# A change to a kernel

A Trainium2 kernel in raw Bass. Each change is traced through the code before it is run; then its result is given, and at the end why.

## The inputs

From the reference program:

~~~python
D_MODEL = 1024
BATCH = 1
SEQ = 1024
DEPTH = 1
DEC_BATCH = 8
DEC_SEQ = 1
PAST_LEN = 8192
PAGE_SIZE = 128
GLA_HEADS = 4
GLA_DK = 64
GLA_DV = 128
GLA_LOWRANK = 16
GLA_TAU = 16.0
GLA_CHUNK = 64
GLA_QK = GLA_HEADS * GLA_DK
GLA_V = GLA_HEADS * GLA_DV
ML_HEADS = 4
ML_D = 128
ML_CHUNK = 64
ML_W = ML_HEADS * ML_D
S5_GROUP = 16
S5_GROUPS = 32
S5_P = 64
S5_WIDTH = S5_GROUP * S5_GROUPS
MEM_LEN = 256
X_HEADS = 4
X_DH = D_MODEL // X_HEADS
D_FF = 2816
CONV_W = 3
EPS = 1e-6
NEG_BIG = -1e30
IN_SPLIT_SIZES = (GLA_QK, GLA_QK, GLA_V, GLA_V, GLA_LOWRANK,
                  ML_W, ML_W, ML_W, ML_W, ML_HEADS, ML_HEADS,
                  S5_WIDTH, D_MODEL, D_MODEL, D_MODEL)
W_IN_COLS = sum(IN_SPLIT_SIZES)
kernel_name = 'hybrid_gla_mlstm_s5_decoder_step'
~~~

The reference program's inputs, by name, type and shape:

~~~text
x_prompt: float32 [1, 1024, 1024]
x_sample: float32 [8, 1, 1024]
mem_prompt: float32 [1, 256, 1024]
cache_mem_k: float32 [1, 8, 256, 4, 256]
cache_mem_v: float32 [1, 8, 256, 4, 256]
state_gla: float32 [1, 8, 4, 64, 128]
state_mlstm_c: float32 [1, 8, 4, 128, 128]
state_mlstm_n: float32 [1, 8, 4, 128]
state_mlstm_m: float32 [1, 8, 4]
state_s5_re: float32 [1, 8, 32, 64]
state_s5_im: float32 [1, 8, 32, 64]
state_ffn_conv: float32 [1, 8, 2, 5632]
norm_mix: float32 [1, 1024]
w_in: float32 [1, 1024, 7192]
w_gla_alpha: float32 [1, 16, 256]
b_gla_alpha: float32 [1, 256]
gla_head_norm: float32 [1, 512]
b_mlstm_i: float32 [1, 4]
b_mlstm_f: float32 [1, 4]
mlstm_head_norm: float32 [1, 512]
s5_lam_re: float32 [1, 32, 64]
s5_lam_im: float32 [1, 32, 64]
s5_log_dt: float32 [1, 32]
s5_b_re: float32 [1, 32, 64, 16]
s5_b_im: float32 [1, 32, 64, 16]
s5_c_re: float32 [1, 32, 16, 64]
s5_c_im: float32 [1, 32, 16, 64]
s5_d: float32 [1, 512]
s5_w_glu: float32 [1, 512, 512]
w_branch_a: float32 [1, 512, 1024]
w_branch_b: float32 [1, 512, 1024]
w_branch_c: float32 [1, 512, 1024]
w_out: float32 [1, 1024, 1024]
norm_cross: float32 [1, 1024]
norm_mem: float32 [1, 1024]
w_cq: float32 [1, 1024, 1024]
w_ck: float32 [1, 1024, 1024]
w_cv: float32 [1, 1024, 1024]
w_co: float32 [1, 1024, 1024]
norm_ffn: float32 [1, 1024]
w_ffn_up: float32 [1, 1024, 5632]
ffn_conv_w: float32 [1, 3, 5632]
ffn_conv_b: float32 [1, 5632]
w_ffn_down: float32 [1, 2816, 1024]
norm_final: float32 [1024]
~~~

## The kernel

This version passes the check below. Parts that the changes do not touch are left out, as marked.

~~~python
import concourse.bass as bass
from concourse import mybir
from contextlib import ExitStack
import math
import numpy as np
F32 = mybir.dt.float32
F32R = mybir.dt.float32r
U8 = mybir.dt.uint8
ACT = mybir.ActivationFunctionType
ALU = mybir.AluOpType
AX = mybir.AxisListType
D = 1024
T = 1024
B = 8
N = T + B
TG, NTG = 344, 3
KT = D // 128
# ... lines 18 to 20 left out
MEM = 256
EPS = 1e-6
NEG = -1.0e30
LEVELS = 8
# ... lines 25 to 34 stand in the diff
SL_CQ, SL_CO = SL_OUT + 8, SL_OUT + 16
SL_FFN = SL_OUT + 24
N_SLABS = SL_FFN + 6 * (NF // 2)
G_SPECIAL, G_SU = 10, 11
# ... lines 39 to 45 left out
BASE = 16512
O_XH = BASE
O_XL = O_XH + KT * N * 4
O_WRAW = O_XL + KT * N * 4
O_WH = O_WRAW + 8192
O_WL = O_WH + 8192
O_WPL = O_WL + 8192
O_TMP = O_WPL + N * 4
O_RB = O_TMP + 2 * N * 4
O_GT = O_RB + N * 4
O_ROWS = O_GT + N * 4
O_CST = O_ROWS + N * 4
# ... lines 58 to 72 stand in the diff
    def __init__(self, eng, sem):
        self.eng, self.sem, self.n = eng, sem, 0
        self.i, self.per = None, 0
    def enter(self, i, per):
        self.i, self.per, self.first = i, per, self.n
# ... lines 78 to 80 left out
    def link(self, ins):
        self.n = self.n + 1
        ins.then_inc(self.sem, 1)
        self.eng.wait_ge(self.sem, self.n if self.i is None else self.i * self.per + self.n)
        return ins
def counts(*steps):
    return lambda name, times: (times - 1) * len(steps) + steps.index(name) + 1
def program(nc, I, O):
    ctx = ExitStack()
    with ctx:
        def sem(name):
            return ctx.enter_context(nc.semaphore(name))
        def at(name, shape, off, dt=F32):
            return nc.alloc_sbuf_tensor_at(name, shape, dt, offset=off)
        ctx.enter_context(nc.sbuf_tensor("fence", [128, (229344 - BASE) // 4], F32))
        ps = ctx.enter_context(nc.psum_tensor("ps", [128, 8, 512], F32))
        XH = at("XH", [128, KT, N], O_XH, F32R)
        XL = at("XL", [128, KT, N], O_XL, F32R)
        WRAW = at("WRAW", [128, 2, 8, 128], O_WRAW)
        WH = at("WH", [128, 2, 8, 128], O_WH, F32R)
        WL = at("WL", [128, 2, 8, 128], O_WL, F32R)
        STAGE2 = at("STAGE2", [128, N], O_WPL)
        TMP = at("TMP", [128, 2, N], O_TMP)
        RB = at("RB", [128, N], O_RB)
# ... lines 105 to 112 left out
        CF = cst("CF", [128, 4, 128])
        IDENT, MASKNEG, ONES = (CF[:, k, :] for k in (0, 2, 3))
        LVL = cst("LVL", [128, LEVELS, 128], U8, 1)
        SC = cst("SC", [128, 64])
        GAIN = SC[:, 0:40].rearrange("p (a b) -> p a b", b=8)
        BALPHA, GLAN, MLN, S5D = SC[:, 40:42], SC[:, 42:46], SC[:, 46:50], SC[:, 50:54]
        SGN, EPSC, BIF, NSGN = SC[:, 54:55], SC[:, 55:56], SC[:, 56:57], SC[:, 57:58]
        WALPHA = cst("WALPHA", [16, 256])
        NRM = cst("NRM", [128, 16])
        UNIT, MASKR = cst("UNIT", [128, 128], F32R), cst("MASKR", [128, 128], F32R)
        PICK = cst("PICK", [128, 8], F32R)
        def area(name, shape, first, dt=F32):
            assert first + math.prod(shape[1:]) <= ARENA, (name, first + math.prod(shape[1:]), ARENA)
            return at(name, shape, O_ARENA + 4 * first, dt)
        def acc(slot):
            return ps[:, 3 * slot:3 * slot + 3, 0:TG]
        def t3(ap):
            return ap.rearrange("p (a b) -> p a b", b=TG)
        def two(k):
            return ps[:, k:k + 2, :].rearrange("p a (c i) -> p (a c) i", i=128)
        consts_in = sem("consts_in")
        w_loaded = [sem("w_loaded0"), sem("w_loaded1")]
        w_hi, w_lo = sem("w_hi"), sem("w_lo")
        acc_ready, acc_free = sem("acc_ready"), [sem("acc_free0"), sem("acc_free1")]
        sq_ready, norm_dve, norm_pe, norm_act = sem("sq_ready"), sem("norm_dve"), sem("norm_pe"), sem("norm_act")
        norm_tail, norm_rb = sem("norm_tail"), sem("norm_rb")
        xn_ready, xh_ready, xl_ready = sem("xn_ready"), sem("xh_ready"), sem("xl_ready")
        act_step, dve_step = sem("act_step"), sem("dve_step")
        block = ctx.enter_context(nc.Block())
        def evacuated(eng, groups):
            eng.wait_ge(acc_free[0], (groups + 1) // 2)
            eng.wait_ge(acc_free[1], groups // 2)
        def sp_weights(sp):
            def slab(j):
                if j >= 2:
# ... lines 148 to 158 stand in the diff
                    g = FILL_SLAB.index(j - 4)
                    sp.wait_ge(fl_free, g + 1)
                    sp.dma_start(I["spill"][g], staged(g)).then_inc(fl_stored, 16)
                slab(j)
                if j - 4 in FILL_SLAB:
# ... lines 164 to 171 stand in the diff
                    sp.wait_ge(w_lo, i * 2 + s + first - 1)
                    src = I["wslabs"][bass.ds(i * 2 + s + first, 1)].rearrange("a p k m -> (a p) k m")
                    sp.dma_start(WRAW[:, (s + 1) % 2], src).then_inc(w_loaded[(s + 1) % 2], 16)
        def act_hi(act, n, slot, loaded, done):
            act.wait_ge(w_loaded[slot], loaded)
            if done is not None:
                act.wait_ge(acc_ready, done)
            nc.scalar.activation(WH[:, slot], WRAW[:, slot], ACT.Copy).then_inc(w_hi, 1)
        def dve_lo(dve, n, slot):
            dve.wait_ge(w_hi, n + 1)
            nc.vector.tensor_tensor(WL[:, slot], WRAW[:, slot], WH[:, slot].bitcast(F32),
                                    ALU.subtract).then_inc(w_lo, 1)
        def split_step(pe, out, slot, xh, xl, w, k, nk):
            for t in range(len(out)):
                pe.matmul(out[t], WH[:, slot, w, :], xh(k, t), start=(k == 0), stop=False)
                pe.matmul(out[t], WH[:, slot, w, :], xl(k, t), start=False, stop=False)
            for t in range(len(out)):
                last = pe.matmul(out[t], WL[:, slot, w, :], xh(k, t), start=False, stop=(k == nk - 1))
            return last
        def split_product(pe, out, slot, xh, xl, k0, nk, step=1):
            for k in range(nk):
                last = split_step(pe, out, slot, xh, xl, k0 + k * step, k, nk)
            return last
        def xh_cols(k, t):
            return XH[:, k, t * TG:(t + 1) * TG]
        def xl_cols(k, t):
            return XL[:, k, t * TG:(t + 1) * TG]
        def banks(slot):
# ... lines 200 to 217 stand in the diff
            return range((filled(point) - FILL[FILL_AT[point]][1]) // KT, filled(point) // KT)
        def act_fill(act, point):
            for g in groups_in(point):
                n = FILL_SLAB[g]
# ... lines 222 to 228 stand in the diff
                dve_lo(dve, FILL_SLAB[g] + 2, FILL_SLAB[g] % 2)
        def pe_project(pe, n0, g0, count, xh=None, xl=None):
            xh, xl = xh or xh_cols, xl or xl_cols
# ... lines 232 to 241 left out
        def act_project(act, n0, g0, count, dst, z0, scale=1.0):
# ... lines 243 to 255 left out
        def dve_project(dve, n0, count):
            if count > 1:
                with dve.Fori(0, count // 2) as i:
                    for s in range(2):
                        dve_lo(dve, i * 2 + (n0 + s + 2), (n0 + s) % 2)
            if count % 2:
                dve_lo(dve, n0 + count + 1, (n0 + count - 1) % 2)
        def pe_start(pe, n0, g0, ks, xl):
            for s in range(2):
                n, g = n0 + s, g0 + s
                pe.wait_ge(w_lo, n + 1)
                pe.wait_ge(acc_free[g % 2], g // 2)
                for k in range(KT):
                    if s == 0:
# ... lines 270 to 291 stand in the diff
                act.wait_ge(norm_dve, done)
            nc.scalar.activation(TMP[:, slot, 0:width], tile, ACT.Square).then_inc(sq_ready, 1)
        def dve_sum(dve, count, first, slot, width, before):
            dve.wait_ge(sq_ready, count + 1)
            if first:
                nc.vector.tensor_copy(SS[:, 0:width], TMP[:, slot, 0:width]).then_inc(norm_dve, 1)
            else:
# ... lines 299 to 334 stand in the diff
            cols = 2 if width == MEM else 9
            dve.wait_ge(norm_act, 2 * k + 1)
            st.link(nc.vector.reciprocal(NRM[:, 0:cols], NRM[:, 0:cols]))
            if width == N:
                st.link(nc.vector.tensor_scalar(SS[:, T:N], IDENT[:, 120:128], NRM[:, 8:9], None, ALU.mult))
            c = min(width, T) // 128
            nc.vector.tensor_tensor(SS[:, 0:c * 128].rearrange("p (c i) -> p c i", i=128),
# ... lines 342 to 472 stand in the diff
        def nxt(name, shape):
# ... lines 474 to 476 left out
        SPAR = nxt("SPAR", [128, 3, 32])
        USS = at("USS", [8, 8, 8, 16], O_ARENA + 4 * pos[0])
        SB, SCC = nxt("SB", [128, 2, 32, 16]), nxt("SCC", [128, 2, 32, 16])
        H0 = nxt("H0", [128, 2, 32, 8])
# ... lines 481 to 493 left out
        GK = nxt("GK", [128, 128])
        US, HN = nxt("US", [128, 8, 8]), nxt("HN", [128, 8, 8])
        SOUT, USS2 = nxt("SOUT", [128, 32, 9]), nxt("USS2", [8, 128])
        STAGE = nxt("STAGE", [128, N])
# ... lines 498 to 505 stand in the diff
        s5_zero = sem("s5_zero")
# ... lines 507 to 511 left out
        W = lambda k: W32[:, k, :] if k < 17 else WP[:, k - 17, :]
        def pool_s5_prepare(pool, st):
# ... lines 514 to 520 stand in the diff
            L(nc.gpsimd.tensor_scalar(W(7), W(6), 1.0 / (2 * math.pi), 12582912.0, M, AD))
# ... lines 522 to 526 left out
            for c in (c1, c2, c3):
                L(nc.gpsimd.tensor_scalar(W(8), W(7), -c, None, M))
# ... lines 529 to 536 stand in the diff
            tt(PW[:, 1, :, 1], W(1), W(2), M)
# ... lines 538 to 549 left out
            lr, li = SPAR[:, 0, :], SPAR[:, 1, :]
            L(nc.gpsimd.tensor_scalar(W(13), ar, -1.0, None, AD))
# ... lines 552 to 558 stand in the diff
            tt(W(15), W(11), W(14), M)
            tt(W(11), ai, lr, M)
# ... lines 561 to 566 stand in the diff
            fr = W(15).unsqueeze(2).to_broadcast([128, 32, 16])
            fi = W(16).unsqueeze(2).to_broadcast([128, 32, 16])
# ... lines 569 to 628 left out
        def pool_s5(pool, st):
            pool.wait_ge(xl_ready, 2 * KT)
            for q in range(1, 4):
# ... lines 632 to 642 stand in the diff
                    act.wait_ge(s5_pe, s5_at("yt", q))
# ... lines 644 to 647 left out
# ... lines 648 to 654 stand in the diff
                act_fill(act, f"s{q}a")
# ... lines 656 to 694 left out
        def dve_s5(dve, st):
            L = st.link
            tt = lambda o_, a, b_, op: L(nc.vector.tensor_tensor(o_, a, b_, op))
# ... lines 698 to 704 stand in the diff
                dve_fill(dve, f"s{q}a")
# ... lines 706 to 753 left out
# ... lines 754 to 760 stand in the diff
                    last = pe.transpose(ps[:, 3 + j // 4, (j % 4) * 128:(j % 4) * 128 + 128], su[:, j, :], IDENT)
# ... lines 762 to 817 left out
                pe.transpose(ps[:, 7, 0:8], USS2[:, :], IDENT[0:8, 0:8]).then_inc(s5_pe, 1)
        SUH, SUL = area("SUH", [128, 4, N], 4 * N, F32R), area("SUL", [128, 4, N], 8 * N, F32R)
        glu_in, glu_sig, glu_out, yc_stored = sem("glu_in"), sem("glu_sig"), sem("glu_out"), sem("yc_stored")
        glu_hi, glu_lo = sem("glu_hi"), sem("glu_lo")
        def pe_glu(pe):
            pe.wait_ge(fl_free, 8)
            def step(m, k):
                return split_step(pe, banks((GR_GLU + m) % 2), (SL_GLU + m // 2) % 2,
                                  lambda k, t: SUH[:, k, t * TG:(t + 1) * TG],
                                  lambda k, t: SUL[:, k, t * TG:(t + 1) * TG], 4 * (m % 2) + k, k, 4)
            pe.wait_ge(w_lo, SL_GLU + 1)
# ... lines 829 to 841 left out
            def hi(q):
                nc.scalar.activation(SUH[:, q, :], SUT[:, q, :], ACT.Copy).then_inc(glu_hi, 1)
# ... lines 844 to 866 left out
        def dve_glu(dve):
            dve.wait_ge(glu_in, 4)
            for m in range(4):
                dve.wait_ge(glu_sig, m + 1)
                dve.sem_inc(acc_free[(GR_GLU + m) % 2], 1)
                nc.vector.tensor_tensor(SUT[:, m, :], SUT[:, m, :], TMP[:, m % 2, :], ALU.mult).then_inc(glu_out, 1)
                if m % 2:
# ... lines 874 to 885 stand in the diff
# ... lines 886 to 900 left out
        MQ = area("MQ", [128, 4 * N], 0)
        MK = area("MKV", [128, 8 * N], 4 * N)
        MQT = MQ[:, :].rearrange("p (h n) -> p h n", n=N)
        MKT = MK[:, 0:4 * N].rearrange("p (h n) -> p h n", n=N)
# ... lines 905 to 915 left out
        BCOL = nxt("BCOL", [128, NCH, 4])
# ... lines 917 to 931 left out
        mq_in, mk_in = sem("mq_in"), sem("mk_in")
# ... lines 933 to 943 left out
        def pool_mlstm(pool):
            for h in range(4):
# ... lines 946 to 948 left out
                pool.dma_start(CS[:, :, :], I["c0"][h]).then_inc(ml_cs_in, 16)
                pool.wait_ge(ml_dve, ml_did("cn", h + 1))
# ... lines 951 to 961 stand in the diff
            act.wait_ge(ml_x, 1)
            st.link(nc.scalar.activation(R[3][:, :], R[3][:, :], ACT.Exp, scale=-1.0))
            nc.scalar.activation(R[3][:, :], R[3][:, :], ACT.Ln, bias=1.0).then_inc(ml_l1, 1)
# ... lines 965 to 1214 left out
        GVT = area("GV", [128, 4, N], 4 * N)
        GQT, GKT = area("GQ", [128, 2, N], 8 * N), area("GK", [128, 2, N], 10 * N)
# ... lines 1217 to 1230 left out
        gl_in = sem("gl_in")
# ... lines 1232 to 1340 left out
        def dve_gla(dve, st):
# ... lines 1342 to 1362 left out
            for hp in range(2):
# ... lines 1364 to 1392 left out
                for c in range(NCH):
                    for h2 in range(2):
                        pr = slice(64 * h2, 64 * h2 + 64)
                        col = (c % 2) * 256 + 128 * h2
                        ins = nc.vector.scalar_tensor_tensor(out=SZ[pr, c + 1, h2, :], in0=SZ[pr, c, h2, :],
# ... lines 1398 to 1433 left out
                dve_fill(dve, f"g{hp}o")
                if hp == 0:
# ... lines 1436 to 1443 stand in the diff
                                     start=True, stop=True)
# ... lines 1445 to 1523 left out
        YLA, MG = area("YLA", [128, 4, N], 4 * N, F32R), area("MG", [128, KT, N], 12 * N)
        YHB, YLB = at("YHB", [128, 4, N], O_XH, F32R), at("YLB", [128, 4, N], O_XL, F32R)
        RAWB = at("RAWB", [128, 4, N], O_XL)
        ZS = area("ZS", [128, 2, N], 20 * N)
# ... lines 1528 to 1530 left out
        z_in, z_sig = [sem("z_in0"), sem("z_in1")], sem("z_sig")
# ... lines 1532 to 1540 left out
        def pool_gates(pool):
            pool.wait_ge(fl_stored, 16 * FILLED)
            pool.wait_ge(gl_out, 64)
            pool.wait_ge(gl_oso, 2)
# ... lines 1545 to 1551 stand in the diff
                with pe.Fori(0, 2) as i:
# ... lines 1553 to 1634 left out
        def low(name, shape, first, dt=F32):
# ... lines 1636 to 1654 left out
        def dve_next(dve, st, n0, g0, k, ks, gain, rest=None):
# ... lines 1656 to 1794 left out
            def keys(h, dh):
                return (h * 2 + dh) * 256
# ... lines 1797 to 2177 left out
            def total(i):
                t, m = divmod(i, KT)
                dve.wait_ge(sq_ready, KT * 4 + i + 1)
                if m == 0:
                    nc.vector.tensor_copy(SS[:, third(t)], SQ[:, i % 4, :]).then_inc(norm_dve, 1)
                else:
                    dve.wait_ge(norm_dve, 36 + i)
                    nc.vector.tensor_tensor(SS[:, third(t)], SS[:, third(t)], SQ[:, i % 4, :], AD).then_inc(norm_dve, 1)
            def root_inverse(t):
                dve.wait_ge(norm_act, 8 + 3 * t + 1)
                nc.vector.reciprocal(NRM[:, 0:3], NRM[:, 0:3]).then_inc(norm_tail, 1)
# ... lines 2189 to 2236 left out
            pool_ffn(pool)
# ... lines 2238 to 2243 stand in the diff
            act_s5(act)
# ... lines 2245 to 2290 left out
def lay_out(x):
# ... lines 2292 to 2299 left out
    def slabs(w):
        return w.reshape(KT, 128, -1, 128).transpose(2, 1, 0, 3)
# ... lines 2302 to 2306 left out
    cut, pos_ = {}, 0
    for n_, s_ in zip(names, sizes):
        cut[n_] = w_in[:, pos_:pos_ + s_]
# ... lines 2310 to 2314 left out
    glu = half(f["s5_w_glu"][0])
    glu = np.stack([np.concatenate([glu[m], glu[m + 1]], 1) for m in (0, 2)])
# ... lines 2317 to 2324 left out
    for c in range(1, NF // 2):
# ... lines 2326 to 2334 stand in the diff
    cf[:, 0] = np.eye(128, dtype=np.float32)
# ... lines 2336 to 2338 left out
    lvl = z((128, LEVELS, 128), np.float32)
# ... lines 2340 to 2345 left out
    sc = z((128, 64), np.float32)
# ... lines 2347 to 2388 left out
    I = {k: nc.dram_tensor(f"in_{k}", v.shape, mybir.dt.from_np(v.dtype), kind="ExternalInput").ap()
         for k, v in arrays.items()}
    O = {k: nc.dram_tensor(f"out_{k}", s, F32, kind="ExternalOutput").ap() for k, s in _OUT.items()}
    for k in ("yb", "yc"):
        I[k] = nc.dram_tensor(f"scratch_{k}", (128, 4, N), F32, kind="Internal").ap()
    I["spill"] = nc.dram_tensor("scratch_spill", (FILLED, 128, N), F32, kind="Internal").ap()
# ... lines 2395 to 2421 left out
    I, O = tensors(nc, arrays)
# ... lines 2423 to 2425 left out
~~~

## The check

Each version is built for the chip and then run in the instruction-level simulator with its race detector on. The run must end, and the outputs must be finite and agree with the reference within bounds. A version can fail by a data race, a semaphore race, a deadlock, NaN or inf, wrong values, a read of memory that it has not written, or a refusal by the build. The simulator fills memory that was never written with NaN and refuses most reads of bytes that still belong to an earlier tile.

## Change 1, to the kernel above

~~~diff
--- before.py
+++ after.py
@@ -25,10 +25,11 @@
 SL_CK, SL_CV = 0, 8
 SL_SPECIAL = 16
 SL_SU = 17
-SL_MQ, SL_GLU, SL_MV = 21, 29, 31
-SL_GQ, SL_GKV = 35, 37
-SL_MO = 43
-SL_Z = 47
+SL_ZC = 21
+SL_MQ, SL_GLU, SL_MV = 25, 33, 35
+SL_GQ, SL_GKV = 39, 41
+SL_MO = 47
+SL_Z = 51
 SL_GR = 71
 SL_GATE = 75
 SL_OUT = SL_GATE + 12
@@ -58,15 +59,16 @@
 CST_BYTES = 6144
 O_ARENA = O_CST + CST_BYTES
 ARENA = (229344 - O_ARENA) // 4
-FILL = [(f"s{q}{p}", k) for q in range(4) for p, k in
+FILL = [("w", 4 * KT)]
+FILL += [(f"s{q}{p}", k) for q in range(4) for p, k in
         (("a", 1), ("b", 2), ("c", 5), ("d", 5), ("f", 2), ("g", 1))]
 FILL += [(f"m{h}{p}", k) for h in range(4) for p, k in
          (("a", 1), ("b", 4), ("c", 3), ("d", 3), ("e", 3), ("f", 2))]
 FILL += [(f"g{p}{c}", k) for p in range(2) for c, k in
-         (("a", 6), ("b", 1), ("c", 1), ("d", 8), *((str(l), 8) for l in range(LEVELS)), ("o", 8), ("t", 8))]
+         (("a", 6), ("b", 1), ("c", 1), ("d", 8), *((str(l), 6) for l in range(LEVELS)), ("o", 8), ("t", 8))]
 FILL_AT = {p: i for i, (p, k) in enumerate(FILL)}
-FILL_SLAB = list(range(SL_MQ, SL_MQ + 8)) + list(range(SL_GQ, SL_GQ + 8)) + list(range(SL_Z, SL_Z + 24))
-FILL_SCALE = [128.0 ** -0.5] * 4 + [1.0] * 4 + [64.0 ** -0.5] * 2 + [1.0] * 30
+FILL_SLAB = [n for first, count in ((SL_ZC, 4), (SL_MQ, 8), (SL_GQ, 8), (SL_Z, 20)) for n in range(first, first + count)]
+FILL_SCALE = [1.0] * 4 + [128.0 ** -0.5] * 4 + [1.0] * 4 + [64.0 ** -0.5] * 2 + [1.0] * 26
 FILLED = len(FILL_SLAB)
 assert sum(k for p, k in FILL) == KT * FILLED
 class Steps:
@@ -148,11 +150,12 @@
                     sp.wait_ge(w_lo, j - 1)
                 sp.dma_start(WRAW[:, j % 2], I["wslabs"][j]).then_inc(w_loaded[j % 2], 16)
             def toeplitz(q):
-                sp.wait_ge(s5_zero, 1)
+                sp.wait_ge(s5_zero, 2)
                 sp.wait_ge(s5_act, s5_out("gk", q + 1))
                 for t in range(8):
                     o_ = 16 * (7 - t)
                     sp.dma_start(TT[0:128 - o_, t, :], GK[o_:128, :]).then_inc(tt_in, 16)
+            sp.dma_start(SC[:], I["sc"]).then_inc(sc_in, 16)
             first = FILL_SLAB[-1] + 5
             for j in range(first):
                 if j - 4 in FILL_SLAB:
@@ -164,8 +167,6 @@
                     for q in range(4):
                         if FILL_SLAB.index(j - 4) + 1 == filled(f"s{q}a") // KT:
                             toeplitz(q)
-                elif j == FILL_SLAB[0] + 3:
-                    toeplitz(0)
             assert (N_SLABS - first) % 2 == 0 and first % 2 == 1
             with sp.Fori(0, (N_SLABS - first) // 2) as i:
                 for s in range(2):
@@ -200,18 +201,22 @@
             return [ps[:, 3 * slot + t, 0:TG] for t in range(NTG)]
         fl_ready, fl_free, fl_stored = sem("fl_ready"), sem("fl_free"), sem("fl_stored")
         def staged(g):
-            return (STAGE if g < 8 else STAGE2)[:, :]
+            return (STAGE if g < 12 else STAGE2)[:, :]
         def filled(point):
             return sum(k for p, k in FILL[:FILL_AT[point] + 1])
+        def fill_bank(g):
+            return (g + 1) % 2 if g < 4 else 0
         def pe_fill(pe, point):
             done = filled(point)
             for f in range(done - FILL[FILL_AT[point]][1], done):
                 g, k = divmod(f, KT)
                 if k == 0:
                     pe.wait_ge(w_lo, FILL_SLAB[g] + 1)
-                    if g:
-                        pe.wait_ge(fl_free, g)
-                last = split_step(pe, banks(0), FILL_SLAB[g] % 2, xh_cols, xl_cols, k, k, KT)
+                    if g < 2:
+                        evacuated(pe, G_SU + 3 + g)
+                    else:
+                        pe.wait_ge(fl_free, g if g >= 4 else g - 1)
+                last = split_step(pe, banks(fill_bank(g)), FILL_SLAB[g] % 2, xh_cols, xl_cols, k, k, KT)
                 if k == KT - 1:
                     last.then_inc(fl_ready, 1)
         def groups_in(point):
@@ -222,7 +227,7 @@
                 act.wait_ge(fl_ready, g + 1)
                 if g:
                     act.wait_ge(fl_stored, 16 * g)
-                nc.scalar.activation(t3(staged(g)), acc(0), ACT.Copy, scale=FILL_SCALE[g]).then_inc(fl_free, 1)
+                nc.scalar.activation(t3(staged(g)), acc(fill_bank(g)), ACT.Copy, scale=FILL_SCALE[g]).then_inc(fl_free, 1)
                 act_hi(act, n + 2, n % 2, 16 * (n // 2 + 2), None)
         def dve_fill(dve, point):
             for g in groups_in(point):
@@ -270,22 +275,17 @@
                         pe.wait_ge(xl_ready, KT * ks + k + 1)
                     last = split_step(pe, banks(g % 2), n % 2, xh_cols, xl, k, k, KT)
                 last.then_inc(acc_ready, 1)
-        def pe_first(pe, n0, g0, ks, xl=None):
-            xl = xl or xl_cols
-            pe.wait_ge(w_lo, n0 + 2)
-            pe.wait_ge(acc_free[0], (g0 + 1) // 2)
-            pe.wait_ge(acc_free[1], g0 // 2)
-            for k in range(KT):
-                pe.wait_ge(xl_ready, KT * ks + k + 1)
-                for s in range(2):
-                    slot, out = (n0 + s) % 2, banks((g0 + s) % 2)
-                    for t in range(NTG):
-                        pe.matmul(out[t], WH[:, slot, k, :], xh_cols(k, t), start=(k == 0), stop=False)
-                        pe.matmul(out[t], WH[:, slot, k, :], xl(k, t), start=False, stop=False)
-                    for t in range(NTG):
-                        last = pe.matmul(out[t], WL[:, slot, k, :], xh_cols(k, t), start=False, stop=(k == KT - 1))
-                    if k == KT - 1:
-                        last.then_inc(acc_ready, 1)
+        def pe_first(pe, n0, g0, ks):
+            order = [(s, k) for s in range(2) for k in range(2)] + [(s, k) for k in range(2, KT) for s in range(2)]
+            for s, k in order:
+                if k == 0:
+                    pe.wait_ge(w_lo, n0 + s + 1)
+                    pe.wait_ge(acc_free[(g0 + s) % 2], (g0 + s) // 2)
+                if s == 0:
+                    pe.wait_ge(xl_ready, KT * ks + k + 1)
+                last = split_step(pe, banks((g0 + s) % 2), (n0 + s) % 2, xh_cols, xl_cols, k, k, KT)
+                if k == KT - 1:
+                    last.then_inc(acc_ready, 1)
         SS = GT
         def act_square(act, done, count, tile, slot, width):
             if done is not None:
@@ -299,36 +299,8 @@
                 dve.wait_ge(norm_dve, before)
                 nc.vector.tensor_tensor(SS[:, 0:width], SS[:, 0:width], TMP[:, slot, 0:width],
                                         ALU.add).then_inc(norm_dve, 1)
-        def act_squares(act, k, src, width):
-            for kt in range(KT):
-                act_square(act, 9 * k + kt - 1 if kt >= 2 else None, KT * k + kt, src[:, kt, :], kt % 2, width)
-        def dve_sums(dve, k, width):
-            for kt in range(KT):
-                dve_sum(dve, KT * k + kt, kt == 0, kt % 2, width, 9 * k + kt)
-        def pe_norm(pe, k, width, groups):
-            pe.wait_ge(norm_dve, 9 * k + 8)
-            last_col = [] if width == MEM else [(8, N - 128)]
-            for c, first in [(c, 128 * c) for c in range(min(width, T) // 128)] + last_col:
-                last = pe.matmul(ps[:, 6, c:c + 1], SS[:, first:first + 128], ONES[:, 0:1], start=True, stop=True)
-            last.then_inc(norm_pe, 1)
-            evacuated(pe, groups)
-            pe.wait_ge(norm_dve, 9 * k + 9)
-            for t in range(-(-width // TG)):
-                c = slice(t * TG, min((t + 1) * TG, width))
-                last = pe.matmul(ps[:, t, 0:c.stop - c.start], ONES, SS[:, c], start=True, stop=True)
-            last.then_inc(norm_pe, 1)
-        def act_norm(act, k, ks, width, hi=None):
-            cols = 2 if width == MEM else 9
-            act.wait_ge(norm_pe, 2 * k + 1)
-            nc.scalar.activation(NRM[:, 0:cols], ps[:, 6, 0:cols], ACT.Sqrt, bias=EPSC,
-                                 scale=1.0 / D).then_inc(norm_act, 1)
-            act.wait_ge(norm_pe, 2 * k + 2)
-            o, p = (t3(RB[:, :]), acc(0)) if width == N else (RB[:, 0:width], ps[:, 0, 0:width])
-            nc.scalar.activation(o, p, ACT.Copy).then_inc(norm_act, 1)
-            if hi is not None:
-                act_round(act, k, hi, width)
-        def act_round(act, k, hi, width):
-            for kt in range(KT):
+        def act_round(act, k, hi, width, tiles):
+            for kt in tiles:
                 act.wait_ge(xn_ready, KT * k + kt + 1)
                 nc.scalar.activation(hi[:, kt, :], TMP[:, kt % 2, 0:width], ACT.Copy).then_inc(xh_ready, 1)
         def dve_norm_diag(dve, st, k, width):
@@ -342,131 +314,235 @@
                                     IDENT.unsqueeze(1).to_broadcast([128, c, 128]),
                                     NRM[:, 0:c].unsqueeze(2).to_broadcast([128, c, 128]), ALU.mult).then_inc(norm_dve, 1)
             dve.wait_ge(norm_act, 2 * k + 2)
-        def dve_norm(dve, st, kn, k, src, g, width, hi, lo):
-            dve_norm_diag(dve, st, kn, width)
-            for kt in range(KT + 1):
-                if kt < KT:
-                    nc.vector.scalar_tensor_tensor(out=TMP[:, kt % 2, 0:width], in0=src[:, kt, :],
-                                                   scalar=GAIN[:, g, kt:kt + 1], in1=RB[:, 0:width],
-                                                   op0=ALU.mult, op1=ALU.mult).then_inc(xn_ready, 1)
-                if kt >= 1:
-                    dve_rest(dve, k, kt - 1, width, hi, lo)
         def dve_rest(dve, k, kt, width, hi, lo):
             dve.wait_ge(xh_ready, KT * k + kt + 1)
             nc.vector.tensor_tensor(lo[:, kt, :], TMP[:, kt % 2, 0:width], hi[:, kt, :].bitcast(F32),
                                     ALU.subtract).then_inc(xl_ready, 1)
             dve.wait_ge(xl_ready, KT * k + kt + 1)
-        MEMT = at("MEMT", [128, KT, MEM], O_XL)
-        MEMH = at("MEMH", [128, KT, MEM], O_XL + 4 * 2048, F32R)
-        MEML = at("MEML", [128, KT, MEM], O_XL + 4 * 4096, F32R)
-        LVLIN = at("LVLIN", [128, LEVELS, 128], O_XL + 4 * 6144)
+        MEMT = at("MEMT", [128, KT, MEM], O_XL + 2 * N * 4)
+        MEMH = at("MEMH", [128, KT, MEM], O_XL + 6 * N * 4, F32R)
+        MEML = at("MEML", [128, KT, MEM], O_XH + 6 * N * 4, F32R)
+        LVLIN = at("LVLIN", [128, LEVELS, 128], O_XH + 2 * N * 4)
+        sc_in, mem_half = sem("sc_in"), sem("mem_half")
         MEMK = area("MEMK", [128, KT, MEM], 0)
         MEMV = area("MEMV", [128, 2, D], 2048)
         XIN = area("XIN", [128, KT, N], ARENA - KT * N)
         mem_in, x_in, mem_kv_out = sem("mem_in"), sem("x_in"), sem("mem_kv_out")
         v_step = sem("v_step")
         def pool_load_first(pool):
-            pool.dma_start(MEMT[:], I["memT"]).then_inc(mem_in, 16)
-            for dst, name in ((CF, "cf"), (LVLIN, "lvl"), (SC, "sc"), (WALPHA, "walpha")):
+            pool.dma_start(MEMT[:, 4:8], I["memT"][:, 4:8]).then_inc(mem_in, 16)
+            pool.dma_start(CF[:], I["cf"]).then_inc(mem_in, 16)
+            pool.dma_start(SPAR[:], I["s5par"]).then_inc(mem_in, 16)
+            pool.dma_start(XIN[:], I["xT"]).then_inc(x_in, 16)
+            for dst, name in ((SB, "s5b"), (SCC, "s5c"), (H0, "s5h0")):
+                pool.dma_start(dst[:], I[name]).then_inc(s5_in, 16)
+            for dst, name in ((LVLIN, "lvl"), (WALPHA, "walpha")):
                 pool.dma_start(dst[:], I[name]).then_inc(consts_in, 16)
-            for dst, name in ((SPAR, "s5par"), (SB, "s5b"), (SCC, "s5c"), (H0, "s5h0")):
-                pool.dma_start(dst[:], I[name]).then_inc(s5_in, 16)
-            pool.dma_start(XIN[:], I["xT"]).then_inc(x_in, 16)
         def act_store_mem(act):
             evacuated(act, 10)
             act.dma_start(O["mem_k"], MEMK[:]).then_inc(mem_kv_out, 16)
             act.dma_start(O["mem_v"], MEMV[:]).then_inc(mem_kv_out, 16)
+        def act_load_first(act):
+            act.dma_start(MEMT[:, 0:4], I["memT"][:, 0:4]).then_inc(mem_half, 16)
         def act_mem(act):
-            act.wait_ge(mem_in, 16)
-            act_squares(act, 0, MEMT, MEM)
-            act_hi(act, 0, 0, 16, None)
-            act_hi(act, 1, 1, 16, None)
-            act.wait_ge(consts_in, 64)
-            act.wait_ge(s5_in, 64)
+            def raised(k):
+                nc.scalar.activation(MEMH[:, k, :], MEMT[:, k, :], ACT.Copy, scale=GAIN[:, 1, k:k + 1]).then_inc(xh_ready, 1)
+            def square(k):
+                act_square(act, k - 1 if k >= 2 else None, k, MEMT[:, k, :], k % 2, MEM)
+            def square_x(k):
+                if k == 0:
+                    act.wait_ge(x_in, 16)
+                act_square(act, 8 + k if k >= 2 else None, KT + k, XIN[:, k, :], k % 2, N)
+            def hi(n, ready=None, step=None):
+                if ready is not None:
+                    act.wait_ge(acc_ready, ready)
+                if step is not None:
+                    act.wait_ge(v_step, step)
+                act_hi(act, None, n % 2, 16 * (n // 2 + 1), None)
+            def values_out(f):
+                for mt in range(2):
+                    last = nc.scalar.activation(MEMV[:, mt, 512 * f:512 * f + 512], ps[:, 2 + 2 * f + mt, :], ACT.Copy,
+                                                scale=NRM[:, 12 + mt:13 + mt])
+                last.then_inc(acc_free[f], 1)
+            act.wait_ge(sc_in, 16)
+            act.wait_ge(mem_half, 16)
+            raised(0)
+            hi(0)
+            for k in range(1, KT):
+                if k == 4:
+                    act.wait_ge(mem_in, 48)
+                raised(k)
+            hi(1)
             nc.scalar.activation(W(0), SPAR[:, 2, :], ACT.Exp).then_inc(s5_exp, 1)
-            act_norm(act, 0, 0, MEM, MEMH)
+            for k in range(4):
+                square(k)
+            hi(2, 1)
+            for k in range(4, KT):
+                square(k)
+            hi(3, 2)
             act.wait_ge(s5_red, 1)
             nc.scalar.activation(W(1), W(4), ACT.Exp).then_inc(s5_exp, 1)
-            nc.scalar.activation(W(2), W(5), ACT.Sin).then_inc(s5_sin, 1)
-            nc.scalar.activation(W(3), W(5), ACT.Sin, scale=0.5).then_inc(s5_sin, 1)
-            with act.Fori(0, 4) as i:
-                for s in range(2):
-                    act.wait_ge(acc_ready, i * 2 + (s + 1))
-                    nc.scalar.activation(MEMK[:, bass.ds(i * 2 + s, 1), :].rearrange("p a m -> p (a m)"),
-                                         ps[:, 3 * s, 0:MEM], ACT.Copy).then_inc(acc_free[s], 1)
-                    act_hi(act, None, s, i * 16 + 32, None)
-            act.wait_ge(x_in, 16)
-            act.wait_ge(xl_ready, KT)
-            for f in range(2):
-                for j in range(4 * f, 4 * f + 4):
-                    if j % 4 == 3:
-                        act.wait_ge(acc_ready, 9 + f)
-                    else:
-                        act.wait_ge(v_step, 3 * f + j % 4 + 1)
-                    act_hi(act, None, j % 2, 16 * (j // 2) + 96, None)
-                    if j % 4 == 3:
-                        nc.scalar.activation(MEMV[:, :, 512 * f:512 * f + 512], ps[:, 3 * f:3 * f + 2, :],
-                                             ACT.Copy).then_inc(acc_free[f], 1)
-                    act_square(act, 8 + j, None, XIN[:, j, :], j % 2, N)
+            nc.scalar.activation(W(2), W(5), ACT.Sin).then_inc(s5_exp, 1)
+            nc.scalar.activation(W(3), W(5), ACT.Sin, scale=0.5).then_inc(s5_exp, 1)
+            act.wait_ge(norm_pe, 1)
+            nc.scalar.activation(NRM[:, 12:14], ps[:, 6, 0:2], ACT.Sqrt, bias=EPSC, scale=1.0 / D).then_inc(norm_act, 1)
+            hi(4, 3)
+            act.wait_ge(norm_pe, 2)
+            nc.scalar.activation(RB[:, 0:MEM], ps[:, 7, 0:MEM], ACT.Copy).then_inc(norm_act, 1)
+            for n in range(5, 10):
+                hi(n, n - 1)
+                square_x(n - 5)
+            for n in range(10, 13):
+                hi(n, None, n - 9)
+                square_x(n - 5)
+            hi(13, 9)
+            values_out(0)
+            hi(14, None, 4)
+            act.wait_ge(norm_pe, 3)
+            nc.scalar.activation(NRM[:, 0:9], ps[:, 6, 0:9], ACT.Sqrt, bias=EPSC, scale=1.0 / D).then_inc(norm_act, 1)
+            hi(15, None, 5)
+            act.wait_ge(norm_pe, 4)
+            nc.scalar.activation(t3(RB[:, :]), acc(0), ACT.Copy).then_inc(norm_act, 1)
+            hi(16, None, 6)
+            act_round(act, 1, XH, N, range(0, 1))
+            hi(17, 10)
+            act_round(act, 1, XH, N, range(1, 2))
+            values_out(1)
+            act_round(act, 1, XH, N, range(2, KT))
         def dve_mem(dve, st):
-            dve.wait_ge(mem_in, 16)
-            dve_sums(dve, 0, MEM)
-            dve.wait_ge(consts_in, 64)
-            dve_lo(dve, 0, 0)
-            dve_lo(dve, 1, 1)
-            dve_norm(dve, st, 0, 0, MEMT, 1, MEM, MEMH, MEML)
-            dve_project(dve, SL_CK, 8)
+            def rest(k):
+                dve.wait_ge(xh_ready, k + 1)
+                nc.vector.scalar_tensor_tensor(out=MEML[:, k, :], in0=MEMT[:, k, :], scalar=GAIN[:, 1, k:k + 1],
+                                               in1=MEMH[:, k, :].bitcast(F32), op0=ALU.mult, op1=ALU.subtract).then_inc(xl_ready, 1)
+            def total(k):
+                dve_sum(dve, k, k == 0, k % 2, MEM, k)
+            def total_x(k):
+                dve_sum(dve, KT + k, k == 0, k % 2, N, 9 + k)
+            def keys_out(g):
+                dve.wait_ge(acc_ready, g + 1)
+                nc.vector.tensor_tensor(MEMK[:, g, :], ps[:, g % 6, 0:MEM], RB[:, 0:MEM], ALU.mult).then_inc(acc_free[g % 2], 1)
+            def lo(n):
+                dve_lo(dve, n, n % 2)
+            def root_inverse(first, count):
+                st.link(nc.vector.reciprocal(NRM[:, first:first + count], NRM[:, first:first + count]))
+            def diagonals(first, count):
+                return nc.vector.tensor_tensor(SS[:, 0:count * 128].rearrange("p (c i) -> p c i", i=128),
+                                               IDENT.unsqueeze(1).to_broadcast([128, count, 128]),
+                                               NRM[:, first:first + count].unsqueeze(2).to_broadcast([128, count, 128]),
+                                               ALU.mult)
+            dve.wait_ge(sc_in, 16)
+            dve.wait_ge(mem_half, 16)
+            rest(0)
+            lo(0)
+            for k in range(1, KT):
+                if k == 4:
+                    dve.wait_ge(mem_in, 48)
+                rest(k)
+            lo(1)
+            for k in range(4):
+                total(k)
+            lo(2)
+            for k in range(4, KT):
+                total(k)
+            lo(3)
+            dve.wait_ge(norm_act, 1)
+            root_inverse(12, 2)
+            diagonals(12, 2).then_inc(norm_dve, 1)
+            lo(4)
+            dve.wait_ge(norm_act, 2)
+            for g in range(4):
+                keys_out(g)
+            for n in range(5, 9):
+                lo(n)
+                total_x(n - 5)
+                keys_out(n - 1)
+            for n in range(9, 13):
+                lo(n)
+                total_x(n - 5)
+            lo(13)
+            lo(14)
+            dve.sem_inc(xn_ready, KT)
+            dve.wait_ge(norm_act, 3)
+            root_inverse(0, 9)
+            st.link(nc.vector.tensor_scalar(SS[:, T:N], IDENT[:, 120:128], NRM[:, 8:9], None, ALU.mult))
+            diagonals(0, 8).then_inc(norm_dve, 1)
+            lo(15)
+            dve.wait_ge(consts_in, 32)
+            st.link(nc.vector.tensor_copy(LVL[:], LVLIN[:]))
             dve.wait_ge(s5_red, 2)
-            nc.vector.reciprocal(W(14), W(11)).then_inc(s5_rec, 1)
-            st.link(nc.vector.tensor_copy(LVL[:], LVLIN[:]))
-            st.link(nc.vector.memset(SS[:, :], 0.0))
-            with dve.Fori(0, 4) as i:
-                for s in range(2):
-                    dve_lo(dve, i * 2 + (SL_CV + s + 2), s)
-                    dve_sum(dve, i * 2 + (8 + s), False, s, N, i * 2 + (9 + s))
+            nc.vector.reciprocal(W(14), W(11)).then_inc(s5_zero, 1)
+            lo(16)
+            dve.wait_ge(norm_act, 4)
+            for kt in range(KT + 1):
+                if kt < KT:
+                    nc.vector.scalar_tensor_tensor(out=TMP[:, kt % 2, :], in0=XIN[:, kt, :], scalar=GAIN[:, 0, kt:kt + 1],
+                                                   in1=RB[:, :], op0=ALU.mult, op1=ALU.mult).then_inc(xn_ready, 1)
+                if kt >= 1:
+                    dve_rest(dve, 1, kt - 1, N, XH, XL)
+                if kt == 1:
+                    lo(17)
         def pe_mem(pe):
-            pe.wait_ge(consts_in, 64)
-            pe_norm(pe, 0, MEM, 0)
-            pe.wait_ge(xl_ready, KT)
-            def keys(n, s):
-                pe.wait_ge(w_lo, n + 1)
-                split_product(pe, [ps[:, 3 * s, 0:MEM]], s, lambda k, t: MEMH[:, k, :],
-                              lambda k, t: MEML[:, k, :], 0, KT).then_inc(acc_ready, 1)
-            keys(0, 0)
-            keys(1, 1)
-            with pe.Fori(0, 3) as i:
-                for s in range(2):
-                    pe.wait_ge(acc_free[s], i + 1)
-                    keys(i * 2 + (s + 2), s)
+            def keys(g):
+                pe.wait_ge(w_lo, g + 1)
+                if g >= 6:
+                    pe.wait_ge(acc_free[g % 2], (g - 6) // 2 + 1)
+                for k in range(KT):
+                    if g == 0:
+                        pe.wait_ge(xl_ready, k + 1)
+                    last = split_step(pe, [ps[:, g % 6, 0:MEM]], g % 2, lambda k, t: MEMH[:, k, :],
+                                      lambda k, t: MEML[:, k, :], k, k, KT)
+                last.then_inc(acc_ready, 1)
+            def columns(bank, cols):
+                for c, first in enumerate(cols):
+                    last = pe.matmul(ps[:, bank, c:c + 1], SS[:, first:first + 128], ONES[:, 0:1], start=True, stop=True)
+                last.then_inc(norm_pe, 1)
+            for g in range(3):
+                keys(g)
+            pe.wait_ge(mem_in, 48)
+            pe.wait_ge(norm_dve, 8)
+            columns(6, (0, 128))
+            keys(3)
+            pe.wait_ge(norm_dve, 9)
+            pe.matmul(ps[:, 7, 0:MEM], ONES, SS[:, 0:MEM], start=True, stop=True).then_inc(norm_pe, 1)
+            for g in range(4, KT):
+                keys(g)
             def wide(w, s, kk):
                 return w[:, s, 4 * kk:4 * kk + 4, :].rearrange("p a m -> p (a m)")
             for f in range(2):
-                pe.wait_ge(acc_free[f], 4)
+                pe.wait_ge(acc_free[0], 2 + f)
+                pe.wait_ge(acc_free[1], 2 + f)
                 for j in range(4 * f, 4 * f + 4):
                     pe.wait_ge(w_lo, SL_CV + j + 1)
                     s = j % 2
                     for kk in range(2):
                         k = 2 * (j % 4) + kk
                         for mt in range(2):
-                            out = ps[:, 3 * f + mt, :]
+                            out = ps[:, 2 + 2 * f + mt, :]
                             c = slice(mt * 128, mt * 128 + 128)
                             pe.matmul(out, MEMH[:, k, c], wide(WH, s, kk), start=(k == 0), stop=False)
                             pe.matmul(out, MEMH[:, k, c], wide(WL, s, kk), start=False, stop=False)
                             last = pe.matmul(out, MEML[:, k, c], wide(WH, s, kk), start=False, stop=(k == KT - 1))
                     last.then_inc(acc_ready if j % 4 == 3 else v_step, 1)
+                    if j == 4:
+                        pe.wait_ge(norm_dve, 17)
+                        columns(6, [128 * c for c in range(8)] + [N - 128])
+                    if j == 5:
+                        pe.wait_ge(norm_dve, 18)
+                        pe.wait_ge(acc_free[0], 5)
+                        pe.wait_ge(acc_free[1], 4)
+                        for t in range(NTG):
+                            last = pe.matmul(ps[:, t, 0:TG], ONES, SS[:, t * TG:(t + 1) * TG], start=True, stop=True)
+                        last.then_inc(norm_pe, 1)
         SU = area("SU", [128, 4 * N], 0)
         SUT = SU[:, :].rearrange("p (q n) -> p q n", n=N)
         def act_mix_in(act):
-            act_norm(act, 1, 1, N, XH)
             act_project(act, SL_SPECIAL, G_SPECIAL, 1, GT, 0)
             act.wait_ge(mem_kv_out, 32)
             act_project(act, SL_SU, G_SU, 4, SU, 0)
         def dve_mix_in(dve, st):
-            dve_norm(dve, st, 1, 1, XIN, 0, N, XH, XL)
             dve_project(dve, SL_SPECIAL, 1)
             dve_project(dve, SL_SU, 4)
         def pe_mix_in(pe):
-            pe_norm(pe, 1, N, 10)
             pe_first(pe, SL_SPECIAL, G_SPECIAL, 1)
             pe_project(pe, SL_SU + 1, G_SU + 1, 3)
         pos = [4 * N]
@@ -498,8 +574,8 @@
         W32 = at("W32", [128, 32, 32], O_ROWS)
         SCR = at("SCR", [128, 1024], O_WPL)
         T4 = at("T4", [128, 2, 8, 128], O_TMP)
-        s5_rec, pool_step = sem("s5_rec"), sem("pool_step")
-        s5_in, s5_exp, s5_red, s5_sin = sem("s5_in"), sem("s5_exp"), sem("s5_red"), sem("s5_sin")
+        pool_step = sem("pool_step")
+        s5_in, s5_exp, s5_red = sem("s5_in"), sem("s5_exp"), sem("s5_red")
         s5_tables = sem("s5_tables")
         s5_act = sem("s5_act")
         s5_out = counts("tok0", "tok", "decay", "gk", "u", "bt", "st", "su", "swap0", "swap", "y0", "y", "ys")
@@ -514,7 +590,7 @@
             L = st.link
             tt = lambda o_, a, b_, op: L(nc.gpsimd.tensor_tensor(o_, a, b_, op))
             M, AD, SU_ = ALU.mult, ALU.add, ALU.subtract
-            pool.wait_ge(s5_in, 64)
+            pool.wait_ge(mem_in, 48)
             pool.wait_ge(s5_exp, 1)
             tt(W(4), SPAR[:, 0, :], W(0), M)
             tt(W(6), SPAR[:, 1, :], W(0), M)
@@ -529,8 +605,7 @@
                 tt(W(6), W(6), W(8), AD)
             nc.gpsimd.tensor_scalar(W(5), W(6), 3.1415925, -3.1415925, ALU.min, ALU.max).then_inc(s5_red, 1)
             pool.wait_ge(s5_red, 1)
-            pool.wait_ge(s5_sin, 2)
-            pool.wait_ge(s5_exp, 2)
+            pool.wait_ge(s5_exp, 4)
             tt(W(10), W(3), W(3), M)
             L(nc.gpsimd.tensor_scalar(W(10), W(10), -2.0, 1.0, M, AD))
             tt(PW[:, 0, :, 1], W(1), W(10), M)
@@ -552,7 +627,7 @@
             tt(W(11), lr, lr, M)
             tt(W(12), li, li, M)
             nc.gpsimd.tensor_tensor(W(11), W(11), W(12), AD).then_inc(s5_red, 1)
-            pool.wait_ge(s5_rec, 1)
+            pool.wait_ge(s5_zero, 1)
             tt(W(11), W(13), lr, M)
             tt(W(12), ai, li, M)
             tt(W(11), W(11), W(12), AD)
@@ -561,6 +636,7 @@
             tt(W(12), W(13), li, M)
             tt(W(11), W(11), W(12), SU_)
             tt(W(16), W(11), W(14), M)
+            pool.wait_ge(s5_in, 48)
             L(nc.gpsimd.tensor_scalar(SB[:, 1], SB[:, 1], NSGN, None, M))
             L(nc.gpsimd.tensor_scalar(SCC[:, 0], SCC[:, 0], SGN, None, M))
             L(nc.gpsimd.tensor_scalar(H0[:, 1], H0[:, 1], NSGN, None, M))
@@ -632,11 +708,12 @@
                 pool_s5_tables(pool, st, q)
             pool.wait_ge(s5_done, 4)
             pool.dma_start(O["s5_state"], SOUT[:]).then_inc(s5_stored, 16)
-            pool.wait_ge(fl_stored, 16 * 8)
+            pool.wait_ge(fl_stored, 16 * 12)
             pool.wait_ge(s5_stored, 16)
             pool.dma_start(M0[:, :], I["m0"]).then_inc(ml_in, 16)
             pool.dma_start(NS[:, :, :], I["n0"]).then_inc(ml_in, 16)
         def act_s5(act):
+            act_fill(act, "w")
             for q in range(4):
                 act.wait_ge(s5_pe, s5_at("tok", q + 1))
                 if q:
@@ -648,7 +725,7 @@
                 if q:
                     act.wait_ge(s5_pe, s5_at("y", q))
                 else:
-                    act.wait_ge(s5_zero, 2)
+                    act.wait_ge(s5_zero, 3)
                     act.wait_ge(s5_tables, 1)
                 nc.scalar.activation(HST[:, :, 1:128], W(17)[:, 8 * q:8 * q + 8].unsqueeze(2).to_broadcast([128, 8, 127]),
                                      ACT.Copy).then_inc(s5_act, 1)
@@ -698,7 +775,8 @@
             M, AD, SU_ = ALU.mult, ALU.add, ALU.subtract
             nc.vector.memset(TT[:, :, :], 0.0).then_inc(s5_zero, 1)
             nc.vector.memset(HST[:, :, 0:1], 0.0).then_inc(s5_zero, 1)
-            dve.wait_ge(s5_zero, 2)
+            dve.wait_ge(s5_zero, 3)
+            dve_fill(dve, "w")
             for q in range(4):
                 gs = slice(8 * q, 8 * q + 8)
                 rc, rs = RC[q % 2], RS[q % 2]
@@ -754,7 +832,8 @@
                 if q < 3:
                     dve_fill(dve, f"s{q}g")
         def pe_s5(pe):
-            evacuated(pe, G_SU + 4)
+            pe_fill(pe, "w")
+            pe.wait_ge(fl_free, 3)
             for q in range(4):
                 su = SUT[:, q, 0:T].rearrange("p (n j) -> p j n", j=8)
                 for j in range(8):
@@ -874,12 +953,12 @@
                     dve_lo(dve, SL_GLU + m // 2 + 2, (SL_GLU + m // 2) % 2)
         def pool_glu(pool):
             pool.wait_ge(acc_ready, GR_GLU + 4)
-            pool.dma_start(MKT, I["spill"][4:8].rearrange("h p n -> p h n")).then_inc(mk_in, 16)
+            pool.dma_start(MKT, I["spill"][8:12].rearrange("h p n -> p h n")).then_inc(mk_in, 16)
         def pool_store_yc(pool):
             pool.wait_ge(glu_out, 4)
             pool.dma_start(I["yc"], SUT).then_inc(yc_stored, 16)
             pool.wait_ge(yc_stored, 16)
-            pool.dma_start(MQT, I["spill"][0:4].rearrange("h p n -> p h n")).then_inc(mq_in, 16)
+            pool.dma_start(MQT, I["spill"][4:8].rearrange("h p n -> p h n")).then_inc(mq_in, 16)
         hn_sq, hn_sum, hn_rms, hn_done = sem("hn_sq"), sem("hn_sum"), sem("hn_rms"), sem("hn_done")
         def act_headnorm_square(act, tiles):
             nc.scalar.activation(TMP[:, 0, 0:4 * B].rearrange("p (h b) -> p h b", b=B), tiles[:, :, T:N],
@@ -951,11 +1030,11 @@
                 pool.dma_start(O["c_s"][h], CS[:, :, :]).then_inc(ml_out, 16)
                 pool.wait_ge(ml_dve, ml_did("c", h + 1))
                 pool.dma_start(O["c_p"][h], CC[:, NCH, :]).then_inc(ml_out, 16)
-            pool.wait_ge(fl_stored, 16 * 16)
+            pool.wait_ge(fl_stored, 16 * 20)
             pool.wait_ge(ml_dve, ml_did("qn", 4))
-            pool.dma_start(GVT[:, :, :], I["spill"][12:16].rearrange("h p n -> p h n")).then_inc(gl_in, 16)
-            pool.dma_start(GQT[:, :, :], I["spill"][8:10].rearrange("h p n -> p h n")).then_inc(gl_in, 16)
-            pool.dma_start(GKT[:, :, :], I["spill"][10:12].rearrange("h p n -> p h n")).then_inc(gl_in, 16)
+            pool.dma_start(GVT[:, :, :], I["spill"][16:20].rearrange("h p n -> p h n")).then_inc(gl_in, 16)
+            pool.dma_start(GQT[:, :, :], I["spill"][12:14].rearrange("h p n -> p h n")).then_inc(gl_in, 16)
+            pool.dma_start(GKT[:, :, :], I["spill"][14:16].rearrange("h p n -> p h n")).then_inc(gl_in, 16)
             pool.dma_start(O["n_s"], NS[:, :, :]).then_inc(ml_out, 16)
             pool.dma_start(O["m"], MOUT[:, :]).then_inc(ml_out, 16)
         def act_mlstm(act, st):
@@ -1436,8 +1515,9 @@
                     start(1)
                 dve_fill(dve, f"g{hp}t")
         def pe_gla_decay(pe):
-            pe.wait_ge(fl_free, 16)
+            pe.wait_ge(fl_free, 20)
             pe.wait_ge(ml_on, 4)
+            pe.wait_ge(consts_in, 32)
             for hp in range(2):
                 for t in range(NTG):
                     last = pe.matmul(banks(hp)[t], WALPHA[:, hp * 128:hp * 128 + 128], GT[0:16, t * TG:(t + 1) * TG],
@@ -1545,7 +1625,7 @@
             for j in range(24):
                 if j >= 2:
                     pool.wait_ge(z_sig, j - 1)
-                pool.dma_start(ZS[:, j % 2, :], I["spill"][16 + j]).then_inc(z_in[j % 2], 16)
+                pool.dma_start(ZS[:, j % 2, :], I["spill"][j if j < 4 else 16 + j]).then_inc(z_in[j % 2], 16)
         def pe_gates(pe):
             for b in range(3):
                 pe.wait_ge(yl_ready, 4 * b + 4)
@@ -2238,6 +2318,7 @@
         @block.scalar
         def _(act):
             st = Steps(act, act_step)
+            act_load_first(act)
             act_mem(act)
             act_store_mem(act)
             act_mix_in(act)
@@ -2326,9 +2407,9 @@
         ffn += [up[[2 * c, NF + 2 * c, 2 * c + 1, NF + 2 * c + 1]], down[c - 1]]
     ffn += [down[NF // 2 - 1]]
     a["wslabs"] = np.concatenate([slabs(f["w_ck"][0]), wide_slabs(f["w_cv"][0]), slabs(special), slabs(cut["su"]),
-                                  slabs(cut["mq"]), slabs(cut["mk"]), glu, slabs(cut["mv"]),
+                                  slabs(cut["zc"])[0:4], slabs(cut["mq"]), slabs(cut["mk"]), glu, slabs(cut["mv"]),
                                   slabs(cut["gq"]), slabs(cut["gk"]), slabs(cut["gv"]), slabs(cut["mo"]),
-                                  slabs(cut["zc"]), slabs(cut["zb"]), slabs(cut["za"]), slabs(cut["gr"]),
+                                  slabs(cut["zc"])[4:8], slabs(cut["zb"]), slabs(cut["za"]), slabs(cut["gr"]),
                                   gate, slabs(f["w_out"][0]), slabs(f["w_cq"][0]), slabs(f["w_co"][0])] + ffn, 0)
     cf = z((128, 4, 128), np.float32)
     r = np.arange(128)
~~~

### Trace

1. Hunks in order.
 - Slab map: zc's first four slabs go to 21..24, MQ to 25..32, GLU to 33..34, MV to 35, GQ to 39, MO to 47, Z to 51.
 - `FILL`: new point "w" with 32 steps; GLA levels drop from 8 to 6.
 - SP: `SC` DMA first, `s5_zero` 2, toeplitz(0) moved.
 - Fill: STAGE for g < 12, `fill_bank`, new bank waits.
 - `pe_first` is reordered and loses `xl`.
 - Memory phase rewritten: MEMT/MEMH/MEML/LVLIN move, new `sc_in`/`mem_half`, keys in banks 0..5, values in 2..5, norms in 6, 7 and 0..2.
 - `s5_rec`/`s5_sin` fold into `s5_zero`/`s5_exp`.
 - S5: "w" fills, `fl_free` 3.
 - Spill indices and `fl_stored` counts shift in pool code; `pe_gla_decay` moves to 20; `wslabs` reordered.

2. Fill totals. 32 + 4·16 + 4·16 + 2·(6+1+1+8+48+8+8) = 320 = 8·40, so the assert holds. FILL_SLAB is 21..24, 25..32, 39..46, 51..70; the last is 70, `first` = 75, odd as required. FILL_SCALE has 4+4+4+2+26 = 40 entries, and the -0.5 scales fall on mq and gq. `wslabs` puts zc[0:4] at 21 and zc[4:8] at 51. The gate read `j if j < 4 else 16 + j` gives 0..3, then 20..39. These agree.

3. Memory layout, in words. XL holds MEMT at 2064..4112 and MEMH at 6192..8240; XH holds LVLIN at 2064..3088 and MEML at 6192..8240. Could `act_round`, now split, overwrite a live buffer? XH/XL tiles 0 and 1 end at 2064. Tiles 2 onward are rounded only after `hi(17, 10)`, which waits for the last value matmul. LVLIN is copied with `st.link` before any x normalisation. Closed.

4. Are new reads initialised? ACT and DVE wait `sc_in` 16 and `mem_half` 16, then `mem_in` 48 at k = 4. That count covers MEMT's second half, CF and SPAR, and no wait uses a partial count. Pool reads NSGN after `s5_exp` 1, behind ACT's `sc_in` wait. PE waits `mem_in` 48 before ONES, and `consts_in` 32 before WALPHA. The SBUF scale operands are [128,1], which the Trainium skill permits for ACTIVATE.

5. Weight slots. hi(2) waits acc_ready 1, hi(4) waits 3, hi(9) waits 8, hi(10) waits v_step 1, hi(13) acc_ready 9, hi(14..16) v_step 4..6, and hi(17) acc_ready 10. Each is the finish of slab n-2. `lo(n)` waits w_hi n+1, so WL follows too.

6. Bank reuse. keys(6) waits acc_free[0] 1 and keys(7) acc_free[1] 1: groups 0 and 1 are out. Values f=0 use banks 2, 3 after counts 2. At f=1 the counts 3 could include `values_out(0)` instead of key group 4; but PE has already waited w_lo 12, and lo(9) follows keys_out(7) on the DVE. The x broadcast waits 5 and 4, covering bank 2's value output. `pe_first` reaches banks 0..2 after xl_ready 9, behind the RB copy, and banks 3..5 after acc_free[1] 5.

7. Norm counts. Memory sums give norm_dve 1..8, the diagonal 9, x sums 10..17, and the diagonal 18; PE waits 8, 9, 17, 18. square_x(k) waits 8+k, the sum of tile k-2. norm_act 1..4 and norm_pe 1..4 match. `sem_inc(xn_ready, KT)` replaces the removed eight increments.

8. Deadlock? ACT stops at s5_red 1, which Pool reaches with mem_in 48 and s5_exp 1. DVE later stops at s5_red 2, for which Pool needs s5_exp 4, already issued. PE's stop at norm_dve 18 inside j = 5 is met by DVE after norm_act 3, which needs only norm_pe 3 from j = 4. No cycle in the printed lines.

9. "w" fills. g=0 uses slot 1 after evacuated 14, g=1 slot 0 after 15, g=2 slot 1 after fl_free 1, g=3 slot 0 after 2, g=4 slot 0 after 4. `pe.wait_ge(fl_free, 3)` frees slot 1 for the S5 transposes. SP reaches toeplitz(0) at j = 28 after storing g=3; slab 28 needs w_lo 27, supplied by "w". `s5_zero` goes 1, 2, 3, all from the DVE in order.

10. End of S5. Filled steps are now 32 + 64 = 96, so groups 0..11 finish by `s3g`, and g=11 sits in `fill_bank(11)` = 0, banks 0..2. The constants derived from this moved: `fl_stored, 16 * 12`, STAGE for g < 12, and `fl_free, 20` in `pe_gla_decay`. The printed head of `pe_glu` did not: `pe.wait_ge(fl_free, 8)`. In the old file S5 ended with 8 groups, so that wait meant the last fill had left PSUM. Now it means only g=7 has.

11. Does another printed wait cover g=11? `step(m, k)` writes `banks((GR_GLU + m) % 2)`, so m = 0 and m = 1 between them write slot 0. `pe.wait_ge(w_lo, SL_GLU + 1)` is 34, the low part of slab 33; `dve_fill` makes that for slab 31, which is g=10. It says nothing of g=11, slab 32. PE's own fill step orders PE writes only, not ACT's read `acc(fill_bank(g))`.

12. Could `glu_hi`/`glu_lo` order it? If ACT evacuates g=11 before the first `hi(q)`, PE's wait on SUH/SUL would imply it. Those ACT lines and the rest of `pe_glu` are left out. One hint is printed: `if q < 3: dve_fill(dve, f"s{q}g")` keeps the last fill out of its usual place, and the printed `dve_glu` does not hold it, so the final fill's bookkeeping is shifted towards the GLU input work. With ACT arranged likewise, the rounded tiles can be ready while g=11 is still being read. The Trainium skill's PSUM page says a TensorE write and a ScalarE read on one bank and quadrant at once collide, with no arbitration.

13. Remaining places. The later fill g=12 waits fl_free 12. The GLA loads wait fl_stored 320 and read spill 12..19. The m0/n0 loads wait 192. These are consistent.

14. Weighing: the memory rewrite traces clean. The stale `fl_free` 8 in `pe_glu` loses the order between ACT's read of fill group 11 in banks 0..2 and the GLU matmuls. It is the only fault met, and it depends on unseen ACT order. The forecast is a data race on PSUM, with a pass possible if ACT's order covers it.

Verdict before the run: it fails with a data race (chance of passing: 40 in 100).

### Result

The version failed with a data race.

~~~text
PsumBankConflict: PSUM bank conflict (core 0): PE WRITE(ps) and the earlier Activation READ(ps) both use PSUM bank 0, partitions 0-31, and nothing orders them: the earlier instruction is Activation instruction #154 and engine PE is only synchronized with Activation instructions through #153.
Prior Instruction I-1746 : ACT Activation wait:S[fl_stored]>=176 out=[dt.float32@STAGE_103_set:[[1032, 128], [1, 1032]]] in=[dt.float32@ps_set:[[4096, 128], [512, 3], [1, 344]], 0, 1, 0] func=ActivationFunctionType.Copy  update:S[fl_free]++1
Current Instruction I-7457 :  PE Matmult out=[dt.float32@ps_set:[[4096, 128], [1, 344]]] in=[dt.float32r@SUH_107_set:[[4128, 128], [1, 344]], dt.float32r@WH_52_set+1536:[[2048, 128], [1, 128]]] start_tensor_calc=True stop_tensor_calc=False tile_size=(128, 128) tile_position=(0, 0) 
~~~

## Trying a fix

Step 10 found this. The wait `S[fl_stored]>=176` is 16 · 11, so Activation #154 is the copy of fill group 11; the PE write with `SUH` and `WH` is the GLU's matmul into bank 0. The stale `fl_free` 8 in `pe_glu` must become 12.

~~~diff
--- before.py
+++ after.py
@@ -900,5 +900,5 @@
         glu_hi, glu_lo = sem("glu_hi"), sem("glu_lo")
         def pe_glu(pe):
-            pe.wait_ge(fl_free, 8)
+            pe.wait_ge(fl_free, 12)
             def step(m, k):
                 return split_step(pe, banks((GR_GLU + m) % 2), (SL_GLU + m // 2) % 2,
~~~

The twelfth `fl_free` increment is the copy of group 11, so PE starts the GLU only after that read of bank 0. Points through `s3g` give 96 steps, or 12 groups, just as the old count 8 closed the old fills, so a deadlock is unlikely. The main risk is a second fault in the later phases, such as a stale count in a left-out line, which this run never reached. Chance of passing: 82 in 100.

The patched version passed the check.

The pass confirms that the wait for the twelfth evacuation closes the conflict and brings no deadlock; the later phases then passed too. It was not run on a chip. The patch cures the fault and keeps the whole change. It also holds back m = 0, which writes slot 1. The `WH` offset 1536 in the message is weight slot 1 with `w` = 4, so the reported matmul belongs to m = 1; a wait placed only before that matmul was not tried.

## Why change 1 failed

A PSUM slot may be rewritten only after its last evacuation. The rule follows from the code's own waits and from the PSUM skill page, which has authors guard a bank with semaphores. Before the change, the S5 fills numbered 8 groups, so the unchanged wait was the full count and protected the same lines.

A chip could be harmed (not run). The read also waits on a spill store, so the matmul may overwrite the sums first or collide, which the skill page says is not arbitrated and gives wrong data.

The trace in hindsight. Step 10 decided it, and step 11 rightly showed that the `w_lo` wait reaches only g=10. Step 12 rested on left-out ACT and `pe_glu` lines and inferred the order from `if q < 3`. The failing run settles that doubt: the GLU rounding did not bring PE past the read of g=11. Step 14 left the same point open. The trace named no second fault, and the patched version changes only this wait.

To carry over. When groups are added ahead of a stage that reuses a PSUM slot, recompute the evacuation count that every later user of the slot waits for, including waits that the diff does not touch.
